# A change to a kernel

A Trainium2 kernel in raw Bass. Each change is traced through the code before it is run; then its result is given, and at the end why.

## The inputs

From the reference program:

~~~python
D_MODEL = 1024
BATCH = 1
SEQ = 512
DEPTH = 2
DEC_BATCH = 8
DEC_SEQ = 4
PAST_LEN = 4096
PAGE_SIZE = 128
D_FF = 2816
ML_HEADS = 4
ML_DK = 128
ML_DV = D_MODEL // ML_HEADS
GLA_HEADS = 4
GLA_DK = 128
GLA_DV = D_MODEL // GLA_HEADS
GLA_RANK = 16
GLA_TAU = 16.0
LRU_WIDTH = D_MODEL
LRU_BLOCKS = 8
LRU_BW = LRU_WIDTH // LRU_BLOCKS
LRU_C = 8.0
CONV_W = 4
CHUNK = 64
N_BRANCH = 3
EPS = 1e-6
ML_QK = ML_HEADS * ML_DK
GLA_QK = GLA_HEADS * GLA_DK
SPLITS = (ML_QK, ML_QK, D_MODEL, D_MODEL, 2 * ML_HEADS, GLA_QK, GLA_QK, D_MODEL, D_MODEL, GLA_RANK, LRU_WIDTH, LRU_WIDTH, N_BRANCH * D_MODEL)
D_IN = ML_QK * 2 + D_MODEL * 2 + 2 * ML_HEADS + GLA_QK * 2 + D_MODEL * 2 + GLA_RANK + LRU_WIDTH * 2 + N_BRANCH * D_MODEL
kernel_name = 'hybrid_mlstm_gla_rglru_macaron_step'
F32 = jnp.float32
~~~

The reference program's inputs, by name, type and shape:

~~~text
x_prompt: float32 [1, 512, 1024]
x_sample: float32 [8, 4, 1024]
state_mlstm_C: float32 [2, 8, 4, 256, 128]
state_mlstm_n: float32 [2, 8, 4, 128]
state_mlstm_m: float32 [2, 8, 4]
state_gla_S: float32 [2, 8, 4, 128, 256]
state_lru_h: float32 [2, 8, 1024]
state_lru_conv: float32 [2, 8, 3, 1024]
norm_ffn1: float32 [2, 1024]
w_ffn1_in: float32 [2, 1024, 5632]
w_ffn1_out: float32 [2, 2816, 1024]
norm_mix: float32 [2, 1024]
w_in: float32 [2, 1024, 11288]
b_ml_if: float32 [2, 8]
g_ml_norm: float32 [2, 1024]
w_gla_lr2: float32 [2, 16, 512]
b_gla_gate: float32 [2, 512]
g_gla_norm: float32 [2, 1024]
w_conv: float32 [2, 4, 1024]
b_conv: float32 [2, 1024]
w_lru_a: float32 [2, 8, 128, 128]
b_lru_a: float32 [2, 1024]
w_lru_i: float32 [2, 8, 128, 128]
b_lru_i: float32 [2, 1024]
lru_lambda: float32 [2, 1024]
w_out: float32 [2, 1024, 1024]
norm_ffn2: float32 [2, 1024]
w_ffn2_in: float32 [2, 1024, 5632]
w_ffn2_out: float32 [2, 2816, 1024]
norm_final: float32 [1024]
~~~

## The kernel

This version passes the check below. Parts that the changes do not touch are left out, as marked.

~~~python
from contextlib import ExitStack
import concourse.bass as bass
from concourse import mybir
F32 = mybir.dt.float32
F32R = mybir.dt.float32r
I32 = mybir.dt.int32
ALU = mybir.AluOpType
ACT = mybir.ActivationFunctionType
ds = bass.ds
P = 128
D = 1024
KT = D // P
DEPTH = 2
T = 512
SEQS, TS = 8, 4
# ... lines 16 to 19 left out
HEADS = 4
DK = 128
DV = D // HEADS
# ... lines 23 to 26 left out
LEVELS = [64, 32, 16, 8, 4, 2, 1]
NL = len(LEVELS)
NLS = 2
FF_HALVES = [12, 10]
# ... lines 31 to 33 left out
FFN_TILES = 2 * sum(FF_HALVES) + 2 * KT
# ... lines 35 to 37 left out
GATE_TILES = 2
MIX_TILES = GATE_TILES + 2 * HEADS * HEAD_TILES + KT // 2 * LRU_TILES
OUT_BLOCKS, OUT_TILES = KT // 2, KT
# ... lines 41 to 44 left out
TILE_MIX = FFN_TILES
TILE_OUT = TILE_MIX + MIX_TILES
TILE_FFN2 = TILE_OUT + OUT_TILES
LAYER_TILES = TILE_FFN2 + FFN_TILES
V_MIX, V_FFN2, V_NEXT, V_GML, V_GGLA = 0, 8, 16, 24, 32
V_CONV, V_BCONV, V_BA, V_BI, V_LAM, V_BGLA = 40, 72, 80, 88, 96, 104
V_COLS = 108
V_FIRST = DEPTH * V_COLS
V_ALL = V_FIRST + KT
GATE_W = KT * P
# ... lines 55 to 61 left out
        self.eng, self.sem, self.ready, self.n = eng, sem, ready, 0
# ... lines 63 to 72 left out
    def link(self, ins):
        self.n += 1
        ins.then_inc(self.sem, 1)
        self.eng.wait_ge(self.sem, self.n)
CONST_LOADS = 9
def trunk(nc, x_T, w_up1, w_down1, w_mix, w_gates, w_o, w_up2, w_down2, vec, b_if, w_lr2, w_ra, w_ri, consts, level_masks,
          m0, c0, n0, s0, h0, conv0, o_y, o_pc, o_pm, o_ps, o_ph, o_pconv,
          o_sc, o_sn, o_sm, o_ss, o_sh, o_sconv, rows_dram):
    with ExitStack() as ctx:
        def sb(name, shape, dt=F32, where=ctx):
            return where.enter_context(nc.sbuf_tensor(name, shape, dt))
        def sem(name):
            return ctx.enter_context(nc.semaphore(name))
        x = sb("x", [P, KT, N])
        xh = sb("xh", [P, KT, N], F32R)
        xl = sb("xl", [P, KT, N], F32R)
# ... lines 89 to 92 left out
        V = sb("vectors", [P, V_ALL])
# ... lines 94 to 100 left out
        xg = sb("xg", [P, N])
# ... lines 102 to 107 left out
        masks = sb("masks", [P, NL, P], I32)
# ... lines 109 to 114 left out
        t8 = sb("t8", [P, SEQS])
# ... lines 116 to 119 left out
        gwh, gwl = (t[:, FF_HALVES[1]:FF_HALVES[0], :].rearrange("p t n -> p (t n)")[:, 0:GATE_W] for t in (hh, hl))
# ... lines 121 to 127 left out
        qT = sb("qT", [P, N], where=heads)
# ... lines 129 to 131 left out
        seven = sb("seven", [P, NL, N], where=heads)
# ... lines 133 to 151 left out
        lxs = sb("lxs", [P, 2, SEQS, TS + 3], where=lru)
        xc = sb("xc", [P, 2, N], where=lru)
        ii = sb("ii", [P, 2, N], where=lru)
        tt = sb("tt", [P, 2, N], where=lru)
# ... lines 156 to 160 left out
        cv0 = sb("cv0", [P, KT, SEQS, 3], where=lru)
# ... lines 162 to 165 left out
        lru.close()
        def psum(name, shape):
            return ctx.enter_context(nc.psum_tensor(name, shape, F32))
# ... lines 169 to 175 stand in the diff
        tile_done = sem("tile_done")
        tile_free = sem("tile_free")
# ... lines 178 to 183 stand in the diff
        c8_ready = sem("c8_ready")
        c8_in = sem("c8_in")
        gate_loaded = sem("gate_loaded")
# ... lines 187 to 196 left out
        dve_chain, act_chain, pool_chain = sem("dve_chain"), sem("act_chain"), sem("pool_chain")
# ... lines 198 to 210 left out
        l_vec, l_w = sem("l_vectors_loaded"), sem("l_weights_loaded")
# ... lines 212 to 214 left out
        m_ready = sem("m_ready")
# ... lines 216 to 219 left out
        glr = xg[64:80, :]
        kh, bc, eb = sq, acc, sd
        rr, aa = sd, (sq, xg)
        def halves(ap):
            return ap.rearrange("p (a b) -> p a b", a=2)
        def banks(p):
            return p[:, :, 0:HALF]
        block = ctx.enter_context(nc.Block())
        @block.sync
        def _(sp):
            sp.dma_start(V[:], vec).then_inc(vec_loaded, 16)
# ... lines 231 to 234 left out
            def ffn(L, first, w_up, w_down, gates=False):
                n = L * LAYER_BLOCKS + first
                up = down = 0
                for half, tiles in enumerate(FF_HALVES):
                    if gates and half == 1:
                        sp.dma_start(gstage[:], w_gates[L]).then_inc(gate_loaded, 16)
                    with sp.Fori(0, tiles // 2) as i:
                        for j in range(2):
                            load(i * 2 + (n + j), j, w_up[L, i * 2 + (up + j)])
                    n = n + tiles
                    up += tiles
                    with sp.Fori(0, KT // 2) as i:
                        for j in range(2):
                            load(i * 2 + (n + j), j, w_down[L, i * 2 + (down + j), :, 0:tiles * P])
                    n = n + KT
                    down += KT
            sp.wait_ge(init_done, 1)
            with sp.Fori(0, DEPTH) as L:
                ffn(L, 0, w_up1, w_down1, gates=True)
# ... lines 254 to 259 left out
                ffn(L, BLK_FFN2, w_up2, w_down2)
# ... lines 261 to 266 left out
        def _(pool):
# ... lines 268 to 273 left out
            def split(half_n, through, slot, width):
# ... lines 275 to 279 left out
                pool.tensor_tensor(wl[:, slot, 0:width], stage[:, slot, 0:width],
                                   wh[:, slot, 0:width].bitcast(F32), ALU.subtract).then_inc(split_done, 1)
            def run(L, first, blocks, width, first_tile, tiles_each, ahead, before=None):
                half = L * (LAYER_BLOCKS // 2) + first // 2
                t = L * LAYER_TILES + first_tile
                last = t if before is None else L * LAYER_TILES + before
# ... lines 286 to 292 left out
            def gate_weights(L, free):
                pool.wait_ge(gate_loaded, L * 16 + 16)
                pool.wait_ge(tile_done, L * LAYER_TILES + (free + 2))
                chain.restart()
                chain.link(pool.tensor_tensor(gwh, gstage[:], spread(zero_t[:], 1, GATE_W), ALU.add))
                pool.tensor_tensor(gwl, gstage[:], gwh.bitcast(F32), ALU.subtract).then_inc(gate_split, 1)
            def ffn(L, first, first_tile, ahead, gates=False):
                for half, tiles in enumerate(FF_HALVES):
                    run(L, first, tiles, 2 * D, first_tile, 2, ahead)
                    if gates and half == 1:
                        gate_weights(L, first_tile)
                    run(L, first + tiles, KT, tiles * P, first_tile + 2 * tiles, 1, 2)
                    ahead = 1
                    first += tiles + KT
                    first_tile += 2 * tiles + KT
            pool.wait_ge(init_done, 1)
            with pool.Fori(0, DEPTH) as L:
                ffn(L, 0, 0, 1, gates=True)
                run(L, BLK_MIX, MIX_BLOCKS, 2 * D, TILE_MIX + GATE_TILES, 2, 1, before=FFN_TILES)
                run(L, BLK_OUT, OUT_BLOCKS, 2 * D, TILE_OUT, 2, 2)
                ffn(L, BLK_FFN2, TILE_FFN2, 2)
            chain.end()
        @block.tensor
        def _(pe):
            def three_pass(out, lhs, rhs, first, last):
                (lh, ll), (rh, rl) = lhs, rhs
                for a, b, f, z in ((lh, rh, first, False), (ll, rh, False, False), (lh, rl, False, last)):
# ... lines 320 to 322 left out
                pe.wait_ge(split_done, n + 3)
            def tile(t, slot, k_tiles, width, col, act=(xh, xl), weights=(wh, wl), late=None, fresh=None,
                     count=1):
# ... lines 326 to 333 stand in the diff
                    mm = three_pass(lambda h: p[:, h, 0:HALF],
                                    [lambda h, w=w: w[:, c0_:c0_ + P] for w in weights],
                                    [lambda h, a=a: a[:, k, h * HALF:(h + 1) * HALF] for a in act],
                                    k == 0, k == k_tiles - 1)
                mm.then_inc(tile_done, count)
# ... lines 339 to 343 left out
            def ffn_in_block(L, n, t, j, norm=None):
                block_ready(n)
                tile(t, 0, KT, 2 * P, 0, weights=(wh[:, j], wl[:, j]), fresh=norm)
                if norm is not None:
                    pe.wait_ge(acc_ready, norm)
                    norm_squares().then_inc(norm_sum, 1)
                tile(t + 1, 1, KT, 2 * P, P, weights=(wh[:, j], wl[:, j]))
            def ffn(L, first, first_tile, h_base, norm):
                n = L * LAYER_BLOCKS + first
                t = L * LAYER_TILES + first_tile
                hd = L * (2 * sum(FF_HALVES)) + h_base
                for half, tiles in enumerate(FF_HALVES):
                    start = 0
                    if half == 0:
                        for j in range(2):
                            ffn_in_block(L, n + j, t + 2 * j, j, norm if j == 0 else None)
                        start = 1
                    with pe.Fori(start, tiles // 2) as i:
                        for j in range(2):
                            ffn_in_block(L, i * 2 + (n + j), i * 4 + (t + 2 * j), j)
                    n, t, hd = n + tiles, t + 2 * tiles, hd + tiles
# ... lines 365 to 373 stand in the diff
                    pe.wait_ge(tile_free, t + which + 1)
                    for c, tok in enumerate(starts):
                        out = pair[which][:, c // 2, c % 2 * DV:(c % 2 + 1) * DV]
                        for k in range(KT):
                            for a, b, f, z in ((xh, wh, k == 0, False), (xl, wh, False, False),
                                               (xh, wl, False, k == KT - 1)):
# ... lines 380 to 382 left out
            def pair_block(n, t, j, after_first=None):
                block_ready(n)
                tile(t, 0, KT, 2 * P, 0, weights=(wh[:, j], wl[:, j]))
                if after_first:
                    after_first()
# ... lines 388 to 394 stand in the diff
                for c in range(NC + 1):
                    tok = c * C if c < NC else N - C
                    mm = pe.matmul(Q[:, 2, c:c + 1], acc[:, tok:tok + C], ones[:, 0:1], start=True, stop=True)
# ... lines 398 to 413 left out
            def mlstm_head(L, i):
                B = L * HEADS + i
                n = L * LAYER_BLOCKS + i * HEAD_BLOCKS + BLK_MIX
                t = L * LAYER_TILES + i * HEAD_TILES + (TILE_MIX + GATE_TILES)
                taken = L * (8 * HEADS) + i * 4 + 1
# ... lines 419 to 425 stand in the diff
                for c in range(NC):
                    sl = slice(c * C, (c + 1) * C)
                    pe.matmul(Q[:, 0, sl], kT[:, sl], qT[:, sl], start=True, stop=True)
                for c in range(NC):
                    sl = slice(c * C, (c + 1) * C)
                    pe.transpose(Q[:, 1, sl], kT[:, sl], ident[:])
                sm = slice(T, N)
                pe.matmul(Q[0:NS, 2, 0:NS], kT[:, sm], qT[:, sm], start=True, stop=True)
# ... lines 434 to 444 left out
                def over_chunks(v):
                    vs = slice(v * P, (v + 1) * P)
                    for c in range(NC):
                        sl = slice(c * C, (c + 1) * C)
# ... lines 449 to 476 left out
            def gla_head(L, i):
                B = L * HEADS + i
                n = L * LAYER_BLOCKS + i * HEAD_BLOCKS + (BLK_MIX + HEADS * HEAD_BLOCKS)
                t = L * LAYER_TILES + i * HEAD_TILES + (TILE_MIX + GATE_TILES + HEADS * HEAD_TILES)
                pe.wait_ge(b_lr, B * 16 + 16)
                pe.wait_ge(root_done, L * (2 * HEADS) + HEADS + 1 + i)
                for h in range(2):
                    mm = pe.matmul(Q[:, h, 0:HALF], lr2[64:80, :], xg[64:80, h * HALF:(h + 1) * HALF],
# ... lines 485 to 489 left out
                sm = slice(T, N)
# ... lines 491 to 494 left out
                def scores():
                    pe.wait_ge(b_fac, B + 1)
                    for r in range(NL + 1):
                        q = ring(r)
                        for c in range(NC):
                            sl = slice(c * C, (c + 1) * C)
                            lhs, rhs = (kT[:, sl], qT[:, sl]) if r == 0 else (seven[:, r - 1, sl], seven[:, r - 1, sl])
                            mm = pe.matmul(Q[:, q, sl], lhs, rhs, start=True, stop=True)
                        mm.then_inc(b_ring, 1)
                    q = ring(NL + 1)
                    for c in range(NC):
                        sl = slice(c * C, (c + 1) * C)
                        mm = pe.transpose(Q[:, q, sl], kh[:, sl], ident[:])
                    mm.then_inc(b_ring, 1)
                    q = ring(NL + 2)
                    pe.transpose(Q[0:NS, q, P:2 * P], kh[:, sm], ident[:])
                    pe.matmul(Q[0:NS, q, 0:NS], kT[:, sm], qT[:, sm], start=True, stop=True)
                    for e in range(NLS):
                        lv = seven[:, NL - NLS + e, sm]
# ... lines 514 to 519 left out
                def outputs():
# ... lines 521 to 526 left out
                    for v in range(2):
                        vs = slice(v * P, (v + 1) * P)
                        for c in range(NC):
                            sl = slice(c * C, (c + 1) * C)
# ... lines 531 to 544 left out
            def lru_pair(L, i, j2):
                pr = L * (KT // 2) + i * 2 + j2
                n = L * LAYER_BLOCKS + i * 6 + (BLK_MIX + 2 * HEADS * HEAD_BLOCKS + 3 * j2)
                t = L * LAYER_TILES + i * 12 + (TILE_MIX + GATE_TILES + 2 * HEADS * HEAD_TILES + 6 * j2)
# ... lines 549 to 563 left out
            with pe.Fori(0, DEPTH) as L:
                ffn(L, 0, 0, 0, L * (3 * KT) + KT)
# ... lines 566 to 572 left out
                    lru_pair(L, i, 1)
                with pe.Fori(0, OUT_BLOCKS // 2) as i:
                    for j in range(2):
# ... lines 576 to 585 stand in the diff
        @block.scalar
# ... lines 587 to 593 stand in the diff
                act.dma_start(dst[:], consts[0:dst.shape[0], col:col + width]).then_inc(const_loaded, 16)
                col += width
            act.dma_start(masks[:], level_masks).then_inc(const_loaded, 16)
            act.dma_start(bif[:], b_if).then_inc(const_loaded, 16)
            act.dma_start(m0t[:], m0).then_inc(const_loaded, 16)
            def ln_1p_exp_neg_abs(dst, src, done):
# ... lines 600 to 607 stand in the diff
            act.wait_ge(const_loaded, 16 * CONST_LOADS)
            for l in range(DEPTH):
                ln_1p_exp_neg_abs(c8[:, l * KT:(l + 1) * KT],
                                  V[:, l * V_COLS + V_LAM:l * V_COLS + V_LAM + KT], c8_in)
            def norm_root(k, tokens_too=False):
                act.wait_ge(norm_sum, k + 1)
                if tokens_too:
                    act.activation(sdT[:], Q[:, 2, 0:NC + 1], ACT.Sqrt, bias=eps_t[:], scale=1.0 / D)
                act.activation(halves(sd[:]), banks(Q[:, 0:2]), ACT.Sqrt, bias=eps_t[:],
# ... lines 617 to 626 stand in the diff
                    with act.Fori(0, tiles // 2) as i:
                        for j in range(2):
                            tile_taken(i * 4 + (t + 2 * j))
                            act.activation(sg[:], gs[:], ACT.Silu).then_inc(silu_done, 1)
                    t = t + 2 * tiles
# ... lines 632 to 638 stand in the diff
                    tile_taken(t + v)
                    act.activation(Gm[:, v, :], tg[:], ACT.Sigmoid).then_inc(gate_act, 1)
                for v in range(2):
# ... lines 642 to 644 left out
            def head_root():
                act.activation(halves(hsq[:, 1, :]), banks(Q[:, 0:2]), ACT.Sqrt, bias=eps_t[:],
                               scale=1.0 / DV).then_inc(root_done, 1)
            def mlstm_head(L, i):
                B = L * HEADS + i
                t = L * LAYER_TILES + i * HEAD_TILES + (TILE_MIX + GATE_TILES)
                stored = L * (16 * STORES) + i * 48 + 32
                act.dma_start(RB.rearrange("p a b -> p (a b)"),
                              spread(rows_dram[ds(i, 1), :], 0, P)).then_inc(a_rows, 16)
# ... lines 654 to 660 left out
                for c in range(NC):
                    sl = slice(c * C, (c + 1) * C)
# ... lines 663 to 677 left out
            def gla_head(L, i, last=False):
                B = L * HEADS + i
                t = L * LAYER_TILES + i * HEAD_TILES + (TILE_MIX + GATE_TILES + HEADS * HEAD_TILES)
# ... lines 681 to 690 left out
                act.activation(seven[:, 0:NL - NLS, 0:T], seven[:, 0:NL - NLS, 0:T], ACT.Exp, scale=inv)
                act.activation(seven[:, NL - NLS:NL, :], seven[:, NL - NLS:NL, :], ACT.Exp, scale=inv)
                act.activation(eb[:], bc[:], ACT.Exp, scale=inv)
                act.activation(kh[:], kh[:], ACT.Exp, scale=inv).then_inc(b_exp, 1)
# ... lines 695 to 706 left out
            def lru_pair(L, i, j2):
                pr = L * (KT // 2) + i * 2 + j2
                t = L * LAYER_TILES + i * 12 + (TILE_MIX + GATE_TILES + 2 * HEADS * HEAD_TILES + 6 * j2)
                def gates(j):
                    k = pr * 2 + j
                    g = L * V_COLS + i * 4 + (2 * j2 + j)
                    act.wait_ge(l_ri, k + 1)
                    act.activation(halves(rr[:]), banks(Q[:, 0:2]), ACT.Sigmoid, bias=V[:, ds(g + V_BA, 1)])
                    act.activation(halves(ii[:, j]), banks(Q[:, 2:4]), ACT.Sigmoid,
                                   bias=V[:, ds(g + V_BI, 1)]).then_inc(l_sig, 1)
                    act.wait_ge(l_sig, k + 2)
                    c = L * KT + i * 4 + (2 * j2 + j)
                    act.activation(aa[j][:], rr[:], ACT.Exp, scale=c8[:, ds(c, 1)])
                    act.activation(tt[:, j], rr[:], ACT.Tanh, scale=nc8[:, ds(c, 1)]).then_inc(l_at, 1)
                    act.wait_ge(l_min, k + 1)
                    act.activation(tt[:, j], tt[:, j], ACT.Sqrt).then_inc(l_mult, 1)
# ... lines 723 to 727 left out
                gates(1)
                gelu(1)
                for v in range(2):
# ... lines 731 to 737 stand in the diff
                ln_1p_exp_neg_abs(merged[0:HEADS, 6, :], merged[0:HEADS, 5, :], gate_ln)
                act.wait_ge(rows_ready, L + 1)
                act.dma_start(rows_dram, merged[0:HEADS, 0:4, :].rearrange("h a b -> h (a b)")).then_inc(rows_stored, 16)
# ... lines 741 to 751 left out
                act.dma_start(h0t[:], h0[L]).then_inc(l_vec, 16)
                act.dma_start(cv0[:], conv0[L]).then_inc(l_vec, 16)
# ... lines 754 to 757 left out
                    lru_pair(L, i, 1)
                act.wait_ge(lru_done, L * (KT // 2) + KT // 2 + 1)
                for dst, src in ((o_ph[L], ph), (o_sh[L], sh), (o_pconv[L], pcv), (o_sconv[L], scv)):
# ... lines 761 to 768 stand in the diff
        def _(dve):
            chain = Chain(dve, dve_chain, init_done)
            link = chain.link
            tt_, ts_, stt = dve.tensor_tensor, dve.tensor_scalar, dve.scalar_tensor_tensor
            rs2 = halves(rstd[:])
            def tile_ready(t):
                dve.wait_ge(tile_done, t + 3)
            def take(t, slot, dst, scale=None):
                tile_ready(t)
                if scale is None:
                    ins = tt_(halves(dst), banks(pair[slot]), rs2, ALU.mult)
                else:
                    ins = stt(halves(dst), banks(pair[slot]), scale, rs2, ALU.mult, ALU.mult)
# ... lines 782 to 790 stand in the diff
            def residual(t, slot, m, scale):
                tile_ready(t)
                stt(halves(x[:, m, :]), banks(pair[slot]), scale, halves(x[:, m, :]),
                    ALU.mult, ALU.add).then_inc(tile_free, 1)
                dve.wait_ge(tile_free, t + 3)
# ... lines 796 to 802 left out
            def ffn(L, first_tile, h_base, norm, g_col):
                t = L * LAYER_TILES + first_tile
                hd = L * (2 * sum(FF_HALVES)) + h_base
                reciprocal_norm(norm)
                for half, tiles in enumerate(FF_HALVES):
                    with dve.Fori(0, tiles // 2) as i:
                        chain.restart()
                        for j in range(2):
                            tj = i * 4 + (t + 2 * j)
                            take(tj, 0, gs[:])
                            take(tj + 1, 1, us[:])
                            dve.wait_ge(silu_done, hd + i * 2 + (j + 1))
                            link(tt_(hp[:], sg[:], us[:], ALU.mult))
                            hi = hh[:, i * 2 + j, :]
                            link(dve.tensor_copy(hi, hp[:]))
                            tt_(hl[:, i * 2 + j, :], hp[:], hi.bitcast(F32), ALU.subtract).then_inc(h_done, 1)
                            dve.wait_ge(h_done, hd + i * 2 + (j + 1))
                    t, hd = t + 2 * tiles, hd + tiles
                    if half == 1:
                        clear_acc()
                    with dve.Fori(0, KT // 2) as i:
                        chain.restart()
                        for j in range(2):
                            residual(i * 2 + (t + j), j, i * 2 + j, 0.5)
                            if half == 1:
                                prepare(i * 2 + j, g_col + i * 2 + j, norm * KT + i * 2 + (KT + j))
                    t = t + KT
            dve.memset(t8[:], 0.0).then_inc(tile_free, 2)
            dve.wait_ge(tile_free, 2)
            dve.memset(t8[:], 0.0).then_inc(root_done, 1)
            dve.wait_ge(root_done, 1)
            dve.memset(t8[:], 0.0).then_inc(head_samples, 1)
            dve.wait_ge(head_samples, 1)
            dve.memset(t8[:], 0.0).then_inc(l_sig, 1)
            dve.wait_ge(l_sig, 1)
            dve.memset(t8[:], 0.0).then_inc(lru_done, 1)
# ... lines 839 to 845 stand in the diff
            for l in range(DEPTH):
                s_ = slice(l * KT, (l + 1) * KT)
                lam = V[:, l * V_COLS + V_LAM:l * V_COLS + V_LAM + KT]
                link(ts_(t8[:, 0:KT], lam, -1.0, 0.0, ALU.mult, ALU.max))
                link(tt_(t8[:, 0:KT], t8[:, 0:KT], c8[:, s_], ALU.add))
                link(ts_(c8[:, s_], t8[:, 0:KT], -8.0, None, ALU.mult))
                link(ts_(nc8[:, s_], t8[:, 0:KT], 8.0, None, ALU.mult))
# ... lines 853 to 862 stand in the diff
                link(stt(R[7], R[5], 0.0, R[6], ALU.min, ALU.subtract))
                link(dve.tensor_tensor_scan(R[5], reset[0:HEADS, :], R[7], 0.0, ALU.mult, ALU.add))
                link(tt_(R[3], R[4], R[5], ALU.subtract))
                m0_ = m0t[:, ds(L, 1), :].rearrange("p a s -> p (a s)")
                link(tt_(t8[0:HEADS, :], R[7][:, T:N:TS], m0_, ALU.add))
# ... lines 868 to 870 left out
                link(tt_(R[0][:, T:N:TS], R[4][:, T:N:TS], t8[0:HEADS, :], ALU.max))
                link(dve.tensor_tensor_scan(R[7], R[6], R[0], 0.0, ALU.add, ALU.max))
                link(ts_(R[2], R[7], -1.0, None, ALU.mult))
                link(tt_(R[0], R[5], R[7], ALU.subtract))
                link(dve.tensor_copy(R[1][:, 0:C], R[0][:, 0:C]))
                for c in range(1, NC):
                    link(ts_(R[1][:, c * C:(c + 1) * C], R[0][:, c * C:(c + 1) * C], R[7][:, c * C - 1:c * C],
# ... lines 878 to 885 left out
            def take_prompt_values(t):
                tile_ready(t)
                tt_(val[:, 0:NC, 0:DV], pair[0][:].rearrange("p a (b v) -> p (a b) v", b=2),
                    spread(rstdT[:, 0:NC].unsqueeze(2), 2, DV), ALU.mult).then_inc(tile_free, 1)
                dve.wait_ge(tile_free, t + 3)
            def take_sample_values(t):
                tile_ready(t)
                ts_(val[0:NS, NC, 0:DV], pair[1][C - NS:C, 0, 0:DV], rstdT[C - NS:C, NC:NC + 1], None,
                    ALU.mult).then_inc(tile_free, 1)
                dve.wait_ge(tile_free, t + 3)
            def take_gate(L, i, t, slot, v, acts, kind, g_col, between=None):
                take(t, slot, tg[:])
# ... lines 898 to 902 left out
                if kind == "branch":
                    link(stt(Gm[:, v, :], Gm[:, v, :], V[:, ds(g_col, 1)], tg[:], ALU.mult, ALU.mult))
            def states(c_, width, dec, b_of, up, done, base):
# ... lines 906 to 909 left out
                else:
                    ins = stt(Cst[:, c_, 0:width], Cst[:, c_ - 1, 0:width], dec(c_), src, ALU.mult, ALU.add)
                ins.then_inc(done, 1)
                dve.wait_ge(done, base + (c_ + 1))
            def sample_states(decay, pair_, b_, updated, B, number):
                dve.wait_ge(updated, B * 4 + (pair_ + 1))
                for e in range(2):
                    s_ = 2 * pair_ + e
                    k = T + s_ * TS + TS - 1
                    ins = stt(CS[:, s_, :], CS[:, s_, :], decay[:, k:k + 1], Q[:, b_, e * DV:(e + 1) * DV],
                              ALU.mult, ALU.add)
                ins.then_inc(head_samples, 1)
                dve.wait_ge(head_samples, number * 4 + (pair_ + 2))
# ... lines 923 to 926 left out
            def merge_head(i, first, number, done=None):
                dve.wait_ge(root_done, number + 2)
                link(dve.reciprocal(hsq[:, 1, :], hsq[:, 1, :]))
                r = spread(hsq[:, 1, :].unsqueeze(1), 1, 2)
                mo_ = merged[:, ds(i * 2, 2), :]
                if first:
                    link(tt_(mo_, Hh[:], r, ALU.mult))
                else:
                    link(tt_(Hh[:], Hh[:], r, ALU.mult))
                    ins = tt_(mo_, mo_, Hh[:], ALU.add)
                    if done is None:
                        link(ins)
                    else:
                        ins.then_inc(done, 1)
            def mlstm_head(L, i, first=False):
                B = L * HEADS + i
                number = L * (2 * HEADS) + i
                t = L * LAYER_TILES + i * HEAD_TILES + (TILE_MIX + GATE_TILES)
                acts = L * (8 * HEADS) + i * 4
                gcol = L * V_COLS + i * 2 + V_GML
                chain.restart()
                take(t, 0, qT[:])
                take(t + 1, 1, kT[:], DK ** -0.5)
                dve.wait_ge(a_si, B + 1)
                link(tt_(qs[:], qT[:], SI, ALU.mult))
# ... lines 952 to 962 left out
                link(tt_(wS[0:NS, T:N], Ex[0:NS, T:N], Q[0:NS, 2, 0:NS], ALU.mult))
                link(tt_(Kw[:], Q[:, 1, :].rearrange("p (c t) -> p c t", c=NC),
                         spread(exv[:, :, C - 1:C], 2, P), ALU.mult))
# ... lines 966 to 979 stand in the diff
                    link(stt(tg[:, sl], den, -1.0, EM[:, sl], ALU.mult, ALU.max))
                    link(tt_(tg[:, sl], tg[:, sl], den, ALU.max))
# ... lines 982 to 991 left out
                for v in range(2):
                    ins = stt(halves(Hh[:, v, :]), banks(Q[:, 0:2]), -1.0 / DV, halves(Hh[:, v, :]), ALU.mult, ALU.add)
                ins.then_inc(a_hc, 1)
                sample_states(SI, 0, 2, a_us, B, number)
                sample_states(SI, 1, 3, a_us, B, number)
# ... lines 997 to 999 left out
                sample_states(SI, 2, 2, a_us, B, number)
                sample_states(SI, 3, 3, a_us, B, number)
            def gla_head(L, i, first=False):
                B = L * HEADS + i
                number = L * (2 * HEADS) + i + HEADS
                t = L * LAYER_TILES + i * HEAD_TILES + (TILE_MIX + GATE_TILES + HEADS * HEAD_TILES)
                acts = L * (8 * HEADS) + i * 4 + 4 * HEADS
                gcol = L * V_COLS + i * 2 + V_GGLA
                chain.restart()
                dve.wait_ge(b_z, B + 1)
# ... lines 1010 to 1021 stand in the diff
                    ev = seven[:, l, 0:m_].rearrange("p (n a h) -> p n a h", a=2, h=h_)
                    mid = spread(bv[:, :, 0, h_ - 1:h_], 2, h_)
                    tt_(ev[:, :, 1, :], bv[:, :, 1, :], mid, ALU.subtract)
                    ins = tt_(ev[:, :, 0, :], mid, bv[:, :, 0, :], ALU.subtract)
# ... lines 1026 to 1028 left out
                tt_(kh[:, 0:T].rearrange("p (c t) -> p c t", c=NC), spread(bp[:, :, C - 1:C], 2, C), bp, ALU.subtract)
                tt_(kh[:, T:N].rearrange("p (c t) -> p c t", c=SEQS), spread(bs[:, :, TS - 1:TS], 2, TS), bs,
                    ALU.subtract).then_inc(b_diff, 1)
                take(t + 1, 1, kT[:])
                dve.wait_ge(b_exp, B + 1)
                for l in range(NL):
                    if l == NL // 2:
                        take_prompt_values(t + 2)
                    h_ = LEVELS[l]
                    m_ = N if l >= NL - NLS else T
                    ev = seven[:, l, 0:m_].rearrange("p (n a h) -> p n a h", a=2, h=h_)
                    for a, src in ((1, qT), (0, kT)):
                        sv = src[:, 0:m_].rearrange("p (n a h) -> p n a h", a=2, h=h_)
                        tt_(ev[:, :, a, :], ev[:, :, a, :], sv[:, :, a, :], ALU.mult)
                tt_(qs[:], qT[:], eb[:], ALU.mult)
                link(tt_(kh[:], kh[:], kT[:], ALU.mult))
                take_sample_values(t + 3)
                dve.memset(t8[:], 0.0).then_inc(b_fac, 1)
# ... lines 1047 to 1060 left out
                for r in range(NL + 1):
# ... lines 1062 to 1067 left out
                for e in range(NLS):
                    link(dve.copy_predicated(As, masks[0:NS, NL - NLS + e, 0:NS], Q[0:NS, 1, (e + 1) * NS:(e + 2) * NS]))
# ... lines 1070 to 1074 left out
                merge_head(HEADS - 1 if first else i - 1, first, number - 1)
# ... lines 1076 to 1079 left out
                sample_states(eb, 0, 3, b_us, B, number)
                square_sum(b_sq, B, b_sqs)
                take_gate(L, i, t + 7, 1, 1, acts + 3, "branch", gcol + 1,
                          between=lambda: (sample_states(eb, 1, 2, b_us, B, number),
                                           sample_states(eb, 2, 3, b_us, B, number)))
                sample_states(eb, 3, 2, b_us, B, number)
                link(tt_(Hh[:], Hh[:], Gm[:], ALU.mult))
            def lru_pair(L, i, j2):
                pr = L * (KT // 2) + i * 2 + j2
                t = L * LAYER_TILES + i * 12 + (TILE_MIX + GATE_TILES + 2 * HEADS * HEAD_TILES + 6 * j2)
                chain.restart()
                def at(j):
                    return i * 4 + (2 * j2 + j)
                def take_x(j):
# ... lines 1094 to 1104 stand in the diff
                    w = [V[:, ds(col + (V_CONV + KT * a), 1)] for a in range(4)]
                    b = V[:, ds(col + V_BCONV, 1)]
                    ts_(xc[:, j, 0:T], lxp[:, j, 0:T], w[0], b, ALU.mult, ALU.add)
                    link(ts_(xs, lxs[:, j, :, 0:TS], w[0], b, ALU.mult, ALU.add))
                    for a in range(1, 4):
                        stt(xc[:, j, 0:T], lxp[:, j, a:a + T], w[a], xc[:, j, 0:T], ALU.mult, ALU.add)
                        ins = stt(xs, lxs[:, j, :, a:a + TS], w[a], xs, ALU.mult, ALU.add)
# ... lines 1112 to 1114 left out
                    dve.tensor_copy(pcv[:, at(j), :], lxp[:, j, T:T + 3])
                    dve.tensor_copy(scv[:, at(j), :, :], lxs[:, j, :, TS:TS + 3])
                def recur(j):
# ... lines 1118 to 1120 left out
                    stt(tt[:, j], hseq[:, j, :], 1.0, tt[:, j], ALU.add, ALU.mult).then_inc(l_min, 1)
                    link(tt_(ii[:, j], ii[:, j], xc[:, j, :], ALU.mult))
                    dve.wait_ge(l_mult, k + 1)
                    link(dve.memset(tt[:, j, 0:1], 1.0))
                    link(tt_(ii[:, j], ii[:, j], tt[:, j], ALU.mult))
                    starts = slice(T, N, TS)
                    link(tt_(t8[:], aa[j][:, starts], h0t[:, at(j), :], ALU.mult))
                    link(tt_(ii[:, j, starts], ii[:, j, starts], t8[:], ALU.add))
                    link(dve.memset(aa[j][:, starts], 0.0))
                    link(dve.tensor_tensor_scan(hseq[:, j, :], aa[j][:], ii[:, j], 0.0, ALU.mult, ALU.add))
                    dve.tensor_copy(ph[:, ds(at(j), 1)], hseq[:, j, T - 1:T])
                    link(dve.tensor_copy(sh[:, at(j), :], hseq[:, j, T + TS - 1:N:TS]))
                def take_y(v):
                    take(t + 2 + v, v, lyg[:, v, :])
                take_x(0)
                conv(0)
                take_x(1)
                conv(1)
# ... lines 1139 to 1147 stand in the diff
                    link(tt_(tt[:, v], tt[:, v], merged[:, at(v), :], ALU.add))
                    link(dve.tensor_copy(mh[:, at(v), :], tt[:, v]))
                    tt_(ml[:, at(v), :], tt[:, v], mh[:, at(v), :].bitcast(F32), ALU.subtract).then_inc(m_ready, 1)
                    dve.wait_ge(m_ready, pr * 2 + (v + 1))
                dve.memset(t8[:], 0.0).then_inc(lru_done, 1)
# ... lines 1153 to 1158 stand in the diff
                dve.wait_ge(rows_ready, L + 1)
                chain.restart()
                link(dve.memset(val[:, :, DV:DV + P], 1.0))
                mlstm_head(L, 0, first=True)
# ... lines 1163 to 1165 left out
                gla_head(L, 0, first=True)
                chain.hold()
                with dve.Fori(1, HEADS) as i:
                    gla_head(L, i)
# ... lines 1170 to 1176 stand in the diff
                    lru_pair(L, i, 1)
                clear_acc()
                with dve.Fori(0, KT // 2) as i:
                    chain.restart()
                    for j in range(2):
                        residual(L * LAYER_TILES + i * 2 + (TILE_OUT + j), j, i * 2 + j, 1.0)
                        prepare(i * 2 + j, L * V_COLS + i * 2 + (V_FFN2 + j), L * (3 * KT) + i * 2 + (2 * KT + j))
                dve.wait_ge(state_stored, L * (16 * STORES) + 16 * STORES)
                ffn(L, TILE_FFN2, sum(FF_HALVES), L * 3 + 2, L * V_COLS + V_NEXT)
            reciprocal_norm(3 * DEPTH)
            chain.end()
            for m in range(KT):
                g = (DEPTH - 1) * V_COLS + V_NEXT + m
                stt(x[:, m, :], x[:, m, :], V[:, g:g + 1], rstd[:], ALU.mult, ALU.mult).then_inc(y_ready, 1)
def _layout(inputs):
# ... lines 1192 to 1196 left out
    out["x_T"] = xs.T.reshape(KT, P, N).transpose(1, 0, 2)
# ... lines 1198 to 1200 left out
    def down(w):
        w = w.reshape(DEPTH, FF // P, P, KT, P).transpose(0, 3, 2, 1, 4)
        b = np.zeros((DEPTH, 2 * KT, P, FF_HALVES[0] * P), f)
        first = 0
        for h, n in enumerate(FF_HALVES):
            b[:, h * KT:(h + 1) * KT, :, 0:n * P] = w[:, :, :, first:first + n].reshape(DEPTH, KT, P, n * P)
            first += n
# ... lines 1208 to 1213 left out
    qk, g8, r16 = HEADS * DK, 2 * HEADS, a["w_gla_lr2"].shape[1]
# ... lines 1215 to 1217 left out
    for q, k, v, o, br in ((mq, mk, mv, mo, 0), (gq, gk, gv, gg, 1)):
        for h in range(HEADS):
            c1, c2 = slice(h * DK, (h + 1) * DK), slice(h * DV, (h + 1) * DV)
            order += [q[..., c1], k[..., c1], v[..., c2], o[..., c2], mg[..., br * D + h * DV:br * D + (h + 1) * DV]]
    for j in range(KT // 2):
        c2 = slice(j * 2 * P, (j + 1) * 2 * P)
# ... lines 1224 to 1238 left out
    out["w_lr2"] = a["w_gla_lr2"].reshape(DEPTH, r16, HEADS, DK).transpose(0, 2, 1, 3)
# ... lines 1240 to 1295 left out
~~~

## The check

Each version is built for the chip and then run in the instruction-level simulator with its race detector on. The run must end, and the outputs must be finite and agree with the reference within bounds. A version can fail by a data race, a semaphore race, a deadlock, NaN or inf, wrong values, a read of memory that it has not written, or a refusal by the build. The simulator fills memory that was never written with NaN and refuses most reads of bytes that still belong to an earlier tile. The race detector takes semaphore waits and drains, with what follows from them, as order. Queue order serves between TensorE's matmuls and transposes, except in the row-tile case below; on another engine it does not order a compute instruction's write after an earlier compute instruction's read, whatever the distance. It also counts as data races, when nothing orders them, two engines on one PSUM bank and 32-partition quadrant, reads included; two matmuls from different row tiles of one tiling mode into one bank and quadrant; and two Pool instructions in which different Q7 cores both read or both write the same 16 partitions, the cores being counted from each operand's start partition. A wait on an engine's compute instruction covers its earlier compute instructions. Most reads of SBUF or PSUM bytes last written under another tensor's name are refused, padding included.

## Change 1, to the kernel above

~~~diff
--- before.py
+++ after.py
@@ -169,7 +169,7 @@
         pair = [psum("stream_a", [P, 2, 512]), psum("stream_b", [P, 2, 512])]
         Q = psum("mix", [P, 4, 512])
         const_loaded = sem("const_loaded")
-        x_loaded = sem("x_loaded")
+        x_loaded = [sem("x_loaded_0"), sem("x_loaded_1")]
         vec_loaded = sem("vec_loaded")
         block_loaded = [sem("block_loaded_0"), sem("block_loaded_1")]
         split_done = sem("split_done")
@@ -178,6 +178,7 @@
         silu_done = sem("silu_done")
         h_done = sem("h_done")
         sq_ready = sem("sq_ready")
+        xh_ready = sem("xh_ready")
         acc_ready = sem("acc_ready")
         norm_sum = sem("norm_sum")
         sd_ready = sem("sd_ready")
@@ -326,8 +327,8 @@
                 p = pair[slot]
                 pe.wait_ge(tile_free, t + 1)
                 for k in range(k_tiles):
-                    if late and k == k_tiles - 1:
-                        late()
+                    if late and k >= k_tiles - 2:
+                        late(k_tiles - 1 - k)
                     if fresh is not None:
                         pe.wait_ge(acc_ready, fresh - (k_tiles - 1 - k))
                     c0_ = k * width + col
@@ -365,9 +366,8 @@
                     with pe.Fori(0, KT // 2) as i:
                         for j in range(2):
                             block_ready(i * 2 + (n + j))
-                            pe.wait_ge(h_done, hd - 1)
                             tile(i * 2 + (t + j), j, tiles, P, 0, act=(hh, hl), weights=(wh[:, j], wl[:, j]),
-                                 late=lambda: pe.wait_ge(h_done, hd))
+                                 late=lambda left: pe.wait_ge(h_done, hd - left))
                     n, t = n + KT, t + KT
             def value_tiles(t, j):
                 for which, starts in enumerate(([c * C for c in range(NC)], [N - C])):
@@ -388,7 +388,7 @@
                 tile(t + 1, 1, KT, 2 * P, P, weights=(wh[:, j], wl[:, j]))
             def gate_block(L):
                 pe.wait_ge(gate_split, L + 1)
-                tile(L * LAYER_TILES + TILE_MIX, 0, KT, P, 0, weights=(gwh, gwl), count=GATE_TILES,
+                tile(L * LAYER_TILES + (TILE_MIX + 1), 1, KT, P, 0, weights=(gwh, gwl), count=GATE_TILES,
                      fresh=L * (3 * KT) + 2 * KT)
                 pe.wait_ge(acc_ready, L * (3 * KT) + 2 * KT)
                 norm_squares()
@@ -419,7 +419,7 @@
                 pair_block(n, t, 0)
                 block_ready(n + 1)
                 value_tiles(t + 2, 1)
-                pe.wait_ge(tile_free, t + 6)
+                pe.wait_ge(tile_free, t + 4)
                 pe.wait_ge(a_rows, B * 16 + 16)
                 pe.wait_ge(root_done, L * (2 * HEADS) + i + 1)
                 pe.wait_ge(head_samples, taken)
@@ -576,10 +576,9 @@
                         n = L * LAYER_BLOCKS + i * 2 + (BLK_OUT + j)
                         t = L * LAYER_TILES + i * 4 + (TILE_OUT + 2 * j)
                         block_ready(n)
-                        pe.wait_ge(m_ready, L * KT + (KT - 1))
                         for e in range(2):
                             tile(t + e, e, KT, 2 * P, e * P, act=(mh, ml), weights=(wh[:, j], wl[:, j]),
-                                 late=lambda: pe.wait_ge(m_ready, L * KT + KT))
+                                 late=lambda left: pe.wait_ge(m_ready, L * KT + (KT - left)))
                 ffn(L, BLK_FFN2, TILE_FFN2, sum(FF_HALVES), L * (3 * KT) + 3 * KT)
             pe.wait_ge(acc_ready, DEPTH * 3 * KT + KT)
             norm_squares().then_inc(norm_sum, 1)
@@ -587,7 +586,10 @@
         def _(act):
             chain = Chain(act, act_chain, init_done)
             act.wait_ge(init_done, 1)
-            act.dma_start(x[:], x_T).then_inc(x_loaded, 16)
+            act.wait_ge(vec_loaded, 16)
+            for h in range(2):
+                ks = slice(h * (KT // 2), (h + 1) * (KT // 2))
+                act.dma_start(x[:, ks, :], x_T[:, ks, :]).then_inc(x_loaded[h], 16)
             col = 0
             for dst in (ident, ones, neg_p, neg_s, seqm, reset):
                 width = dst.shape[1]
@@ -600,8 +602,12 @@
                 chain.link(act.activation(dst, src, ACT.Abs))
                 chain.link(act.activation(dst, dst, ACT.Exp, scale=-1.0))
                 act.activation(dst, dst, ACT.Ln, bias=one_t[0:dst.shape[0], :]).then_inc(done, 1)
-            act.wait_ge(x_loaded, 16)
+            def high_part(m, g_col):
+                act.activation(xh[:, m, :], x[:, m, :], ACT.Copy, scale=V[:, ds(g_col, 1)]).then_inc(xh_ready, 1)
+            act.wait_ge(vec_loaded, 16)
             for m in range(KT):
+                act.wait_ge(x_loaded[m // (KT // 2)], 16)
+                high_part(m, V_FIRST + m)
                 if m:
                     act.wait_ge(acc_ready, m)
                 act.activation(sq[:], x[:, m, :], ACT.Square).then_inc(sq_ready, 1)
@@ -617,10 +623,11 @@
                                scale=1.0 / D).then_inc(sd_ready, 1)
             def tile_taken(t):
                 act.wait_ge(tile_free, t + 3)
-            def squares(t, m):
+            def squares(t, m, g_col):
                 tile_taken(t)
+                high_part(m, g_col)
                 act.activation(sq[:], x[:, m, :], ACT.Square).then_inc(sq_ready, 1)
-            def ffn(L, first_tile, norm):
+            def ffn(L, first_tile, norm, g_col):
                 t = L * LAYER_TILES + first_tile
                 norm_root(norm)
                 for half, tiles in enumerate(FF_HALVES):
@@ -632,7 +639,7 @@
                     if half == 1:
                         with act.Fori(0, KT // 2) as i:
                             for j in range(2):
-                                squares(i * 2 + (t + j), i * 2 + j)
+                                squares(i * 2 + (t + j), i * 2 + j, g_col + i * 2 + j)
                     t = t + KT
             def gate_tiles(t):
                 for v in range(2):
@@ -731,7 +738,7 @@
                     tile_taken(t + 4 + v)
                     act.activation(tt[:, v], tt[:, v], ACT.Sigmoid).then_inc(l_act, 1)
             with act.Fori(0, DEPTH) as L:
-                ffn(L, 0, L * 3)
+                ffn(L, 0, L * 3, L * V_COLS + V_MIX)
                 norm_root(L * 3 + 1, tokens_too=True)
                 chain.restart()
                 act.wait_ge(gate_in, L + 1)
@@ -761,8 +768,9 @@
                     act.dma_start(dst, src[:]).then_inc(state_stored, 16)
                 with act.Fori(0, KT // 2) as i:
                     for j in range(2):
-                        squares(L * LAYER_TILES + i * 2 + (TILE_OUT + j), i * 2 + j)
-                ffn(L, TILE_FFN2, L * 3 + 2)
+                        squares(L * LAYER_TILES + i * 2 + (TILE_OUT + j), i * 2 + j,
+                                L * V_COLS + i * 2 + (V_FFN2 + j))
+                ffn(L, TILE_FFN2, L * 3 + 2, L * V_COLS + V_NEXT)
             chain.end()
             norm_root(3 * DEPTH)
         @block.vector
@@ -782,9 +790,8 @@
                 ins.then_inc(tile_free, 1)
                 dve.wait_ge(tile_free, t + 3)
             def prepare(m, g_col, n_sq):
-                link(ts_(xg[:], x[:, m, :], V[:, ds(g_col, 1)], None, ALU.mult))
-                link(dve.tensor_copy(xh[:, m, :], xg[:]))
-                tt_(xl[:, m, :], xg[:], xh[:, m, :].bitcast(F32), ALU.subtract)
+                dve.wait_ge(xh_ready, n_sq + 1)
+                stt(xl[:, m, :], x[:, m, :], V[:, ds(g_col, 1)], xh[:, m, :].bitcast(F32), ALU.mult, ALU.subtract)
                 dve.wait_ge(sq_ready, n_sq + 1)
                 tt_(acc[:], acc[:], sq[:], ALU.add).then_inc(acc_ready, 1)
                 dve.wait_ge(acc_ready, n_sq + 1)
@@ -839,7 +846,6 @@
             dve.wait_ge(lru_done, 1)
             clear_acc()
             dve.wait_ge(vec_loaded, 16)
-            dve.wait_ge(x_loaded, 16)
             for m in range(KT):
                 prepare(m, V_FIRST + m, m)
             dve.wait_ge(c8_in, DEPTH)
@@ -853,10 +859,10 @@
             def gate_rows(L):
                 R = [merged[0:HEADS, r, :] for r in range(KT)]
                 tile_ready(L * LAYER_TILES + (TILE_MIX + 1))
-                g = banks(pair[0])
+                g = banks(pair[1])
                 link(tt_(halves(R[4]), g[0:HEADS], rs2[0:HEADS], ALU.mult))
                 link(tt_(halves(R[5]), g[32:32 + HEADS], rs2[32:32 + HEADS], ALU.mult))
-                tt_(halves(glr), g[64:80], rs2[64:80], ALU.mult).then_inc(tile_free, GATE_TILES)
+                tt_(halves(glr), g[64:80], rs2[64:80], ALU.mult).then_inc(tile_free, 1)
                 link(ts_(R[4], R[4], bif[:, ds(L, 1), 0], None, ALU.add))
                 ts_(R[5], R[5], bif[:, ds(L, 1), 1], None, ALU.add).then_inc(gate_in, 1)
                 dve.wait_ge(gate_ln, L + 1)
@@ -966,14 +972,14 @@
                 link(dve.tensor_copy(Kts[:], Q[0:NS, 2, NS:NS + P]))
                 tt_(Kws[:], spread(Kts[:].unsqueeze(1), 1, SEQS),
                     spread(Ex[0:NS, T + TS - 1:N:TS].unsqueeze(2), 2, P), ALU.mult).then_inc(a_kw, 1)
-                if not first:
-                    merge_head(i - 1, True, number - 1)
                 dve.wait_ge(a_cs, B * 32 + 32)
                 link(tt_(qn[:].rearrange("p (s t) -> p s t", t=TS), qs[:, T:N].rearrange("p (s t) -> p s t", t=TS),
                          spread(nS[:, 0, :].unsqueeze(2), 2, TS), ALU.mult))
                 take_gate(L, i, t + 4, 0, 0, acts, "sigmoid", None)
                 for c in range(NC):
                     states(c, DV + P, lambda c: SI[:, c * C + C - 1:(c + 1) * C], lambda c: c, a_u, a_c, B * NC)
+                if not first:
+                    merge_head(i - 1, True, number - 1)
                 take_gate(L, i, t + 5, 1, 1, acts + 1, "sigmoid", None)
                 dve.wait_ge(a_den, B + 1)
                 for sl, den in ((slice(0, T), Q[:, 2, :]), (slice(T, N), Q[:, 3, 2 * NS:3 * NS])):
@@ -1010,12 +1016,11 @@
                 z, l_, la = seven[:, 0, :], seven[:, 1, :], seven[:, 2, :]
                 ts_(halves(z), banks(Q[:, 0:2]), V[:, ds(L * V_COLS + i + V_BGLA, 1)], None,
                     ALU.add).then_inc(b_zin, 1)
+                take(t, 0, qT[:], DK ** -0.5)
                 dve.wait_ge(b_ln, B + 1)
                 link(stt(la, z, 0.0, l_, ALU.min, ALU.subtract))
                 link(dve.tensor_tensor_scan(bc[:], reset[:], la, 0.0, ALU.mult, ALU.add))
                 for l in range(NL):
-                    if l == NL // 2:
-                        take(t, 0, qT[:], DK ** -0.5)
                     h_ = LEVELS[l]
                     m_ = N if l >= NL - NLS else T
                     bv = bc[:, 0:m_].rearrange("p (n a h) -> p n a h", a=2, h=h_)
@@ -1094,11 +1099,12 @@
                     tile_ready(t + j)
                     tt_(lxp[:, j, 3:3 + HALF], pair[j][:, 0, 0:HALF], rstd[:, 0:HALF], ALU.mult)
                     tt_(lxp[:, j, 3 + HALF:3 + T], pair[j][:, 1, 0:T - HALF], rstd[:, HALF:T], ALU.mult)
-                    dve.tensor_copy(lxs[:, j, :, 0:3], cv0[:, at(j), :, :])
                     tt_(lxs[:, j, :, 3:3 + TS],
                         pair[j][:, 1, T - HALF:HALF].rearrange("p (s t) -> p s t", t=TS),
                         rstd[:, T:N].rearrange("p (s t) -> p s t", t=TS), ALU.mult).then_inc(tile_free, 1)
                     dve.wait_ge(tile_free, t + (j + 3))
+                    dve.wait_ge(l_vec, L * 32 + 32)
+                    dve.tensor_copy(lxs[:, j, :, 0:3], cv0[:, at(j), :, :])
                 def conv(j):
                     col = L * V_COLS + i * 4 + (2 * j2 + j)
                     xs = xc[:, j, T:N].rearrange("p (s t) -> p s t", t=TS)
@@ -1139,9 +1145,11 @@
                 take_y(0)
                 recur(0)
                 take_y(1)
+                take(t + 4, 0, tt[:, 0])
                 recur(1)
                 for v in range(2):
-                    take(t + 4 + v, v, tt[:, v])
+                    if v:
+                        take(t + 5, 1, tt[:, 1])
                     dve.wait_ge(l_act, pr * 4 + (3 + v))
                     link(tt_(tt[:, v], tt[:, v], lyg[:, v, :], ALU.mult))
                     link(tt_(tt[:, v], tt[:, v], hseq[:, v, :], ALU.mult))
@@ -1153,6 +1161,8 @@
                 dve.wait_ge(lru_done, pr + 2)
             with dve.Fori(0, DEPTH) as L:
                 ffn(L, 0, 0, L * 3, L * V_COLS + V_MIX)
+                dve.memset(t8[:], 0.0).then_inc(tile_free, 1)
+                dve.wait_ge(tile_free, L * LAYER_TILES + (TILE_MIX + 3))
                 reciprocal_norm(L * 3 + 1)
                 link(dve.reciprocal(rstdT[:], sdT[:]))
                 gate_rows(L)
@@ -1170,7 +1180,6 @@
                 chain.restart()
                 merge_head(HEADS - 1, False, L * (2 * HEADS) + (2 * HEADS - 1), heads_done)
                 dve.wait_ge(heads_done, L + 1)
-                dve.wait_ge(l_vec, L * 32 + 32)
                 link(dve.memset(lxp[:, :, 0:3], 0.0))
                 with dve.Fori(0, KT // 4) as i:
                     lru_pair(L, i, 0)
~~~

### Trace

1. Hunks in diff order:
   - `x_loaded` becomes two semaphores, and `xh_ready` is new.
   - PE `tile`: `late` is called for the last two k, and the down and output tiles lose their early wait.
   - `gate_block`: tile TILE_MIX+1, slot 1 (`stream_b`).
   - PE `mlstm_head`: wait t+6 becomes t+4.
   - ACT: x is loaded in halves, and `high_part` writes `xh`. `squares`/`ffn` take `g_col`.
   - DVE `prepare`: one stt forms `xl`, and `xg` is no longer used there.
   - `gate_rows` reads pair[1] and frees 1. A memset supplies the other `tile_free` increment.
   - DVE `merge_head` moves after `states`, and the GLA `qT` take moves before `b_ln`.
   - `take_x`: the `cv0` copy moves after the tile wait, and the `l_vec` wait moves in.
   - `lru_pair`: take t+4 moves before `recur(1)`.

2. x loading. ACT waits `x_loaded[0]` for m=0..3 and `x_loaded[1]` for m=4..7, 16 each. DVE has lost its own wait, but `dve.wait_ge(xh_ready, n_sq + 1)` follows ACT's read of the same half. V is covered by `vec_loaded` on both engines. Closed.

3. `xh_ready` counts: 8 at the start, then 24 per layer (ffn1, out, ffn2). `n_sq` for ffn1 at L=0 runs 8..15, for out 16..23, for ffn2 24..31. Each needs n_sq+1, the ACT order exactly. PE waits `acc_ready`, and DVE issues that increment after seeing `xh_ready`, so PE sees both `xh` and `xl`.

4. May ACT overwrite `xh[:, m]` while PE reads it? `tile_taken(t)` needs tile_free t+3, which DVE raises only after tile_done of that down or output tile. PE has then completed all earlier tiles. For x itself, `sq_ready` follows `high_part` on ACT, and DVE waits it before a later residual. Closed. The new operands are SBUF tensors with a [P,1] scale. ScalarE takes a per-partition pointer scale, and stt takes a pointer scalar with two tensors at partition 0.

5. `late` for down tiles, tiles=12. The h_done waits come at k=10 (hd-1) and k=11 (hd). Who orders k=0..9? The first down tile t waits tile_free t+1, so tile t-2 is freed. That tile is `take(tj, 0, ...)` of the last h, issued after DVE waited h_done for the one before. Thus h 0..10 are done.
   Output tile: tile_free TILE_OUT+1 includes the last pair's t+4, and the previous pairs' `m_ready` waits precede it. `mh` 0..5 are ordered, 6 needs 7 and 7 needs 8. Closed.

6. Gate tile. It waits tile_free TILE_MIX+2 = 2 + all FFN tiles, so slot 1 is free. Its tile_done count is 2. The memset takes tile_free to TILE_MIX+3, the value DVE waits for. Mix tile TILE_MIX+2 in slot 0 needs just that, and slot 0's last user was TILE_MIX-2. The next, in slot 1, needs TILE_MIX+4, raised by `gate_rows`. The sums agree, and t8 has no unfinished access there.

7. mLSTM wait t+4: initial 2 plus tiles t and t+1 freed, so `qT` and `kT` are written. The matmuls printed after it read only those and ident. The wait before `val` is read stands in left-out lines.
   `merge_head` now runs after `states`. It still precedes the `a_den` work that rewrites `Hh`, and also the `a_hc` increment that starts the new squares. Its root_done threshold is number+1, which PE already waited for.

8. GLA `qT` take. Does the early take block? Between `b_zin` and the old place DVE signalled nothing to other engines, so no PE progress depended on the skipped lines. ev writes at l=0,1,2 overwrite z, l_ and la, whose readers are linked. Nothing is lost with the moved wait.

9. `take_x`, old form: `tensor_copy(lxs[:, j, :, 0:3], ...)` stood before the tt_ carrying `.then_inc(tile_free, 1)`, so `dve.wait_ge(tile_free, t + (j + 3))` covered the copy too. New form ends:
   `dve.wait_ge(tile_free, ...)`, `dve.wait_ge(l_vec, L * 32 + 32)`, `dve.tensor_copy(lxs[:, j, :, 0:3], cv0[...])`.
   The copy has no increment and no wait after it.

10. What follows for j=0? The order is `take_x(0)`, `conv(0)`. conv first builds access patterns, then issues `ts_(xc[:, j, 0:T], lxp[:, j, 0:T], ...)` without a wait, then `link(ts_(xs, lxs[:, j, :, 0:TS], ...))`. The second reads columns 0..3 of each sequence, of which 0..2 are the copy's bytes. The link's wait comes after this reader, not before it. These lines are all printed, so no hidden wait intervenes. For j=1 the same happens, and again in every pair of both layers.

11. Is the queue enough? "VectorE: DVE Perf Modes" in the Trainium skill says the DRAIN does not make a same-engine read-after-write safe. It also says that one intervening DVE op removed the stale read in the measurement. One does intervene here (the 512-column ts_). Values would therefore probably be right, but the check counts waits and drains as order, and neither lies between the write and the read. Whether the detector excuses such a distance for a read after a write is the remaining doubt.

12. Other `l_vec` uses: `h0t` is read in `recur`, after both `take_x` calls. The `lxp` memset does not need it. Covered.

13. Take t+4 into tt[:, 0] before `recur(1)`. recur(0)'s last read of tt[:, 0] is linked, and ACT's Sqrt is covered by `l_mult`. ACT writes its sigmoid only after tile_free t+7. Slot 0 was freed by `take_y(0)`. PE's order near tile t+4 is left out; no printed line ties it to recur(1).

14. Weighing: counts, slots and handovers hold everywhere else. The one gap is DVE's unordered write of `lxs[..., 0:3]` and read in `conv`, present on every schedule. The forecast is a data race in the first `lru_pair` of layer 0, less certain only because one instruction stands between.

Verdict before the run: it fails with a data race (chance of passing: 22 in 100).

### Result

The version failed with a data race.

~~~text
RaceCondition: Single-core race (core 0)
READ(lxs) without proper synchronization with prior op WRITE(lxs) which is DVE instruction #722, but this READ is only synchronized with DVE instructions through #721.
Prior Instruction I-7867 : DVE TensorCopy out=[dt.float32@lxs_set:[[112, 128], [7, 8], [1, 3]]] in=[dt.float32@cv0_set:R[DVE_tmp_7874][[192, 128], [1, 24]]] 
Current Instruction I-7891 : DVE TensorScalarPtr out=[dt.float32@xc_set+512:[[1088, 128], [1, 32]]] in=[dt.float32@lxs_set:[[112, 128], [7, 8], [1, 4]], dt.float32@vectors_set:R[DVE_tmp_7883][[224, 128], [1, 1]], dt.float32@vectors_set:R[DVE_tmp_7889][[224, 128], [1, 1]]] op0=AluOpType.mult reverse0=False op1=AluOpType.add reverse1=False apply_transpose=False is_tensor_scalar_addr=False is_scalar_tensor_tensor=False is_tensor_tensor_scan=False negate_second_output=False  update:S[dve_chain]++1
~~~

## Why change 1 failed

Another version passed the same check. Against the failing version:

~~~diff
--- before.py
+++ after.py
@@ -1104,7 +1104,7 @@
                         rstd[:, T:N].rearrange("p (s t) -> p s t", t=TS), ALU.mult).then_inc(tile_free, 1)
                     dve.wait_ge(tile_free, t + (j + 3))
                     dve.wait_ge(l_vec, L * 32 + 32)
-                    dve.tensor_copy(lxs[:, j, :, 0:3], cv0[:, at(j), :, :])
+                    link(dve.tensor_copy(lxs[:, j, :, 0:3], cv0[:, at(j), :, :]))
                 def conv(j):
                     col = L * V_COLS + i * 4 + (2 * j2 + j)
                     xs = xc[:, j, T:N].rearrange("p (s t) -> p s t", t=TS)
~~~

The change moved `dve.tensor_copy(lxs[:, j, :, 0:3], cv0[:, at(j), :, :])` from before the `tt_` that carries `.then_inc(tile_free, 1)` to after the two waits. In the old place `dve.wait_ge(tile_free, t + (j + 3))` waited on a later DVE instruction and so covered the copy. In the new place the copy has no increment, and no wait follows it. `conv(j)` then issues `ts_(xc[:, j, 0:T], ...)` and `link(ts_(xs, lxs[:, j, :, 0:TS], ...))`. The second reads columns 0 to 3 of each sequence, three of which the copy wrote, and the wait inside `link` stands behind that read. The message names this pair: the copy I-7867 is DVE instruction #722, and I-7891 is synchronized only through #721.

The repair wraps the copy in `link`, which adds an increment of `dve_chain` and a wait before `conv`. That is real order, so it cures the fault. The deciding rule, that DVE queue order is not synchronization, is in the message. The Trainium skill's Vector engine page agrees that a same-engine read-after-write needs a semaphore, but it also measured that one intervening DVE op removed the stale read. One intervenes here, so harm on a chip is unclear (not run).

The trace in hindsight. The forecast was right. Steps 9 and 10 decided it: copy without increment or wait, link wait after the reader. The result settles step 11's doubt: the detector does not excuse a read after a write with one DVE instruction between. Step 7 left the wait before `val` to omitted lines, and step 13 left PE's order near t+4 there; step 8's statement that DVE signalled nothing before the old place of the take also leans on the lines left out after the `ev` writes, where `ins` is used. The passing version keeps those places unchanged, which clears them for the simulator only.

To carry over. When an instruction without its own increment is moved past the increment and wait that used to cover it, check whether another wait that covers it (one on a later compute instruction of that engine) or an explicit drain lies on that engine between it and the first reader of its bytes.
